# A change to a kernel

A Trainium2 kernel in raw Bass. Each change is traced through the code before it is run; then its result is given, and at the end why.

## The inputs

From the reference program:

~~~python
D_MODEL = 1024
BATCH = 1
SEQ = 1024
DEPTH = 1
DEC_BATCH = 8
DEC_SEQ = 1
PAST_LEN = 4096
PAGE_SIZE = 128
N_HEADS = 8
HEAD_DIM = 64
ATT_DIM = N_HEADS * HEAD_DIM
CONV_DIM = D_MODEL - ATT_DIM
CONV_GROUPS = 8
CONV_WIDTH = 3
Q_BLOCK = 128
EPS = 1e-6
SB_BIAS_INIT = -8.0
PROJ_WIDTHS = (CONV_DIM, CONV_DIM, CONV_DIM, CONV_DIM, ATT_DIM, ATT_DIM, ATT_DIM, ATT_DIM)
PROJ_DIM = 4 * CONV_DIM + 4 * ATT_DIM
kernel_name = "hymba_shortconv_stickbreaking_decode_step"
_drawn_inputs = setup_inputs
def setup_inputs(seed: int = 0) -> dict:
    key = jax.random.key(seed)
    ks = jax.random.split(key, 20)
    n_pages = PAST_LEN // PAGE_SIZE
    n_used = DEC_BATCH * n_pages
    n_pool = n_used + max(1, n_used // 4)
    f32 = jnp.float32
    D = D_MODEL
    page_table = jax.random.permutation(ks[0], n_pool)[:n_used].reshape(DEC_BATCH, n_pages).astype(jnp.int32)
    return {
        "x_prompt": jax.random.normal(ks[1], (BATCH, SEQ, D), f32),
        "x_sample": jax.random.normal(ks[2], (DEC_BATCH, DEC_SEQ, D), f32),
        "c_prompt": jax.random.normal(ks[3], (BATCH, D), f32),
        "c_sample": jax.random.normal(ks[4], (DEC_BATCH, D), f32),
        "cache_k": jax.random.normal(ks[5], (DEPTH, n_pool, PAGE_SIZE, N_HEADS, HEAD_DIM), f32),
        "cache_v": jax.random.normal(ks[6], (DEPTH, n_pool, PAGE_SIZE, N_HEADS, HEAD_DIM), f32),
        "state_conv": jax.random.normal(ks[7], (DEPTH, DEC_BATCH, CONV_WIDTH - 1, CONV_DIM), f32),
        "page_table": page_table,
        "w_ada": jax.random.normal(ks[8], (DEPTH, D, 3 * D), f32) * (0.5 * D ** -0.5),
        "b_ada": jax.random.normal(ks[9], (DEPTH, 3 * D), f32) * 0.02,
        "g_pre": 1.0 + 0.01 * jax.random.normal(ks[10], (DEPTH, D), f32),
        "w_in": jax.random.normal(ks[11], (DEPTH, D, PROJ_DIM), f32) * D ** -0.5,
        "conv_w": jax.random.normal(ks[12], (DEPTH, CONV_WIDTH, CONV_DIM), f32) * CONV_WIDTH ** -0.5,
        "g_conv": 1.0 + 0.01 * jax.random.normal(ks[13], (DEPTH, CONV_DIM), f32),
        "b_sb": SB_BIAS_INIT + 0.1 * jax.random.normal(ks[17], (DEPTH, N_HEADS), f32),
        "g_attn": 1.0 + 0.01 * jax.random.normal(ks[14], (DEPTH, ATT_DIM), f32),
        "w_out": jax.random.normal(ks[15], (DEPTH, CONV_DIM + ATT_DIM, D), f32) * (CONV_DIM + ATT_DIM) ** -0.5,
        "g_post": 1.0 + 0.01 * jax.random.normal(ks[16], (DEPTH, D), f32),
    }
def setup_inputs(seed=0):
    import zlib
    import numpy as np
    out = dict(_drawn_inputs(seed))
    spreads = {}
    factors = {'g_pre': 4.568, 'g_conv': 8.0, 'b_sb': 7.991, 'g_attn': 8.0, 'g_post': 8.0}
    for name, (base, spread) in spreads.items():
        noise = np.random.default_rng([zlib.crc32(name.encode()), seed]).standard_normal(out[name].shape)
        drawn = base * np.exp(spread * noise) if base else spread * noise
        out[name] = __import__('jax').numpy.asarray(drawn.astype(out[name].dtype))
    for name, factor in factors.items():
        out[name] = (out[name] * factor).astype(out[name].dtype)
    return out
~~~

## The kernel

This version passes the check below. Parts that the changes do not touch are left out, as marked.

~~~python
from contextlib import ExitStack
import concourse.bass as bass
from concourse import mybir
F32 = mybir.dt.float32
BF16 = mybir.dt.bfloat16
F32R = mybir.dt.float32r
I32 = mybir.dt.int32
ALU = mybir.AluOpType
ACT = mybir.ActivationFunctionType
AX_X = mybir.AxisListType.X
P = 128
D = 1024
KT = D // P
SEQ = 1024
TT = SEQ // P
NB = 8
# ... lines 17 to 19 left out
HALF = 512
GROUPS = HALF // P
HD = 64
NH = 8
QC = 512
PAGES = 32
# ... lines 26 to 28 left out
CLAMP = 40.0
# ... lines 30 to 36 left out
POOL_CONSTS = 9
SLOTS = 32
ACT_SET = "natural_log_exp_and_others"
# ... lines 40 to 47 stand in the diff
UNITS = [(t, b0, nb, h) for t, b0, nb in PARTS for h in range(2)]
NU = len(UNITS)
CARRIED = [u for u, (t, b0, nb, h) in enumerate(UNITS) if t >= 4 and b0 == 0]
CARRIES = [u for u, (t, b0, nb, h) in enumerate(UNITS) if b0 > 0]
R_BA, R_GP, R_CW, R_GC, R_GA, NPAR = 0, 16, 24, 36, 40, 44
LINKS = 8
# ... lines 54 to 61 stand in the diff
def stick_breaking_mixer(nc, x_prompt, x_sample, c_prompt, c_sample, cache_k, cache_v, state_conv,
                         page_table, w_ada, b_ada, g_pre, w_in, conv_w, g_conv, b_sb, g_attn, w_out,
# ... lines 64 to 66 left out
    with ctx:
# ... lines 68 to 70 left out
        def sem(name):
            return ctx.enter_context(nc.semaphore(name))
        hT = sb("hT", [P, KT, NTP])
# ... lines 74 to 86 left out
        oT = sb("oT", [P, SEQ])
# ... lines 88 to 97 left out
        qsP = sb("qsP", [P, HALF])
        qb = sb("qb", [P, 2, HALF])
        prod = sb("prod", [P, 2, 2 * HALF])
        zd = sb("zd", [P, 2, NH, PAGES])
        zb = sb("zb", [P, NH * PAGES])
        zx = sb("zx", [P, NH * PAGES])
        spd = sb("spd", [P, NH * PAGES])
        keep = sb("keep", [P, NH, PAGES])
        apad = sb("apad", [P, NH, PAGES])
        om = sb("om", [P, HALF])
# ... lines 108 to 111 left out
        e32 = sb("e32", [P, 32])
# ... lines 113 to 116 left out
        ones = sb("ones", [P, P])
# ... lines 118 to 123 left out
        mods = sb("mods", [P, 2 * KT, 9])
# ... lines 125 to 127 left out
        kring = ring[:, 0:4096].rearrange("p (s j c) -> p s j c", s=4, j=2)
        vring = ring[:, 4096:8192].rearrange("p (s j c) -> p s j c", s=4, j=2)
# ... lines 130 to 138 stand in the diff
        x_in = [sem(f"x_in{i}") for i in range(2)]
        ada_full = [sem(f"ada_full{i}") for i in range(2)]
        w_full = [sem(f"w_full{i}") for i in range(2)]
        k_full = [sem(f"k_full{i}") for i in range(4)]
# ... lines 143 to 152 left out
        qs_ps = sem("qs_ps"); qs_copied = sem("qs_copied")
        gate_ps = sem("gate_ps"); gate_step = sem("gate_step"); ssa_zero = sem("ssa_zero")
# ... lines 155 to 161 stand in the diff
        lwT_full = sem("lwT_full"); last_ready = sem("last_ready")
# ... lines 163 to 169 stand in the diff
        s_sig = sem("s_sig"); s_neg = sem("s_neg")
        ob_ready = sem("ob_ready"); bconv_ready = sem("bconv_ready"); sq_done = sem("sq_done")
        group_done = sem("group_done")
        kout = sem("kout"); vout = sem("vout"); out_done = sem("out_done")
        wo_full = [sem(f"wo_full{k}") for k in range(KT)]; xr_full = [sem(f"xr_full{i}") for i in range(4)]
# ... lines 175 to 183 left out
        xs = bcb[0:NB, 0:D]
        cnat = gcb[0:9, 0:D]
# ... lines 186 to 192 stand in the diff
        def wo(k):
            early = {WO_ORDER[0]: qT[:, :], WO_ORDER[1]: sp[:, :, :].rearrange("p h c -> p (h c)"),
# ... lines 195 to 200 left out
        sA, sB = prod[0:NB, 0, :], prod[0:NB, 1, :]
        def yo(t):
            return (ub if t % 2 else oT)[:, 0:D]
# ... lines 204 to 220 left out
        def _(sp_e):
# ... lines 222 to 260 left out
            sp_e.wait_ge(qs_ps, 1)
            def pair_numbers(seq, r):
                _, numbers = nc.values_load_multi_w_load_instructions(
                    pages[0:1, bass.ds(seq * PAGES + (PAGES - 2 - r), 2)], engines=[mybir.EngineType.SP],
                    min_val=0, max_val=cache_k.shape[1] - 1)
                return numbers
            def load_pair(dst, cache, numbers, full):
                for j in range(2):
                    src = cache[0][bass.ds(numbers[1 - j], 1)].rearrange("a p h d -> (a p) (h d)")
                    sp_e.dma_start(dst[:, j, :], src).then_inc(full, 16)
# ... lines 271 to 276 stand in the diff
                    sp_e.wait_ge(v_used, used)
                load_pair(vring[:, rr % 4], cache_v, numbers, v_full[rr % 4])
            def load_quad(g, first, t):
                parity, quad = quad_of(t)
                if quad is not None and not (first and parity == 1):
# ... lines 282 to 307 stand in the diff
                    load_v(NB - 1, rr, NQUAD * (NB - 1) + rr // 2 - 1)
            sp_e.wait_ge(z_full, NU * GROUPS)
            load_wo(WO_ORDER[0])
            sp_e.wait_ge(scan_done, NU * GROUPS)
# ... lines 312 to 318 left out
            sp_e.wait_ge(prod_ready, 32 * GROUPS)
# ... lines 320 to 329 left out
            sp_e.wait_ge(ms_free, MS * GROUPS)
            sp_e.wait_ge(pj_free, PJ * GROUPS)
            sp_e.dma_start(k_sample.rearrange("a b l h d -> (a b l) (h d)"), kS[:, :]).then_inc(out_done, 16)
            sp_e.dma_start(v_sample.rearrange("a b l h d -> (a b l) (h d)"), vS[:, :]).then_inc(out_done, 16)
            y_v = y_prompt.rearrange("b (t p) d -> t (b p) d", p=P)
            for t in range(TT):
# ... lines 336 to 340 left out
                else:
                    sp_e.dma_start(y_v[t][:, 0:HALF], yo(t)[:, 0:HALF]).then_inc(y_out[t % 2], 16)
                    sp_e.wait_ge(y_ready, TT + 1)
                    sp_e.dma_start(y_v[t][:, HALF:D], yo(t)[:, HALF:D]).then_inc(y_out[t % 2], 16)
                if t + 4 <= TT:
                    load_residual(t + 4)
                if t == TT - 2:
# ... lines 348 to 350 left out
                    sp_e.dma_start(conv_sample[0, :, 1, :], om[0:NB, :]).then_inc(out_done, 16)
                    sp_e.dma_start(conv_prompt[0, 0], qb[0:2, 0, :]).then_inc(out_done, 16)
            sp_e.wait_ge(out_done, 16 * 6)
            sp_e.wait_ge(kout, 16 * GROUPS)
# ... lines 355 to 358 left out
        def _(pool):
# ... lines 360 to 376 left out
            def decode_scores(g, k, first):
                pool.wait_ge(red_done, 32 * g + 16 * (k + 1))
                if not (first and k == 0):
                    pool.wait_ge(d_a, 2 * g + k)
                pool.tensor_tensor(zb[:, :].rearrange("p (h r) -> p h r", h=NH), zd[:, k],
                                   bsb[:, :].unsqueeze(2).to_broadcast([P, NH, PAGES]), ALU.add).then_inc(d_zb, 1)
            def decode_softplus(g, k):
                pool.wait_ge(d_ln, 2 * g + k + 1)
                pool.wait_ge(d_rise, 2 * g + k + 1)
                pool.tensor_tensor(spd[:, :], spd[:, :], zx[:, :], ALU.add).then_inc(d_sp, 1)
            def silu_min(g, k):
                pool.wait_ge(s_ln, 2 * g + k + 1)
                pool.wait_ge(s_neg, 2 * g + k + 1)
                pool.tensor_tensor(tmp[:, :], neg[:, :], tmp[:, :], ALU.add).then_inc(s_min, 1)
            def silu_mul(g, k):
                pool.wait_ge(s_sig, 2 * g + k + 1)
                pool.tensor_tensor((gab if k else gcb)[:, :], (gab if k else gcb)[:, :], tmp[:, :], ALU.mult)\
# ... lines 394 to 416 stand in the diff
            pool.wait_ge(ss_var, 1)
            pool.tensor_tensor(rs[:, 0:16], ss[:, 0:16], half[:, 0:16], ALU.pow).then_inc(ss_rstd, 1)
# ... lines 419 to 429 left out
        def _(act):
            def run(out, in_, func, done, **kw):
                nc.scalar.activation(out, in_, func, **kw).then_inc(done, 1)
# ... lines 433 to 449 left out
            run(tmp[0:NB, 0:D], xs, ACT.Square, ssq, accum_out=ss[0:NB, TT:TT + 1])
            def ada_copy(n):
                act.wait_ge(ada_ps, n + 1)
                run(ada_cols(HALF * n, HALF), ps[:, PJB + n % 2, :], ACT.Copy, ada_copied)
            for n in range(2):
                ada_copy(n)
            for n in range(0, 2 * KT, 2):
                if n in ADA_AT:
                    ada_copy(2 + ADA_AT.index(n))
                act.wait_ge(xT_full, n + 1)
# ... lines 460 to 465 stand in the diff
            def load_w(g, s):
                act.dma_start(wsl[:, s % 2, :, :], w_v[PART[s]][bass.ds(g, 1)].rearrange("a p k c -> (a p) k c"))\
                    .then_inc(w_full[s % 2], 16)
            def evac(g, first, last, m):
# ... lines 470 to 487 left out
                else:
                    s, c = (m - 9) // 3, (m - 9) % 3
                    buf, off = ((gcb, 0), (gab, 0), (hcb, 0), (ub, 2), (bcb, 0))[s]
                    if m == 9 and not first:
                        act.wait_ge(group_done, g)
                    run(buf[:, off + CH * c:off + CH * (c + 1)], src[:, 0:CH], ACT.Copy, pj_free)
            def silu_step(g, k, step):
                if step == 0:
                    act.wait_ge(pj_free, PJ * g + (15 if k else 12))
                    if k:
                        act.wait_ge(silu_done, 2 * g + 1)
                    run(tmp[:, :], (gab if k else gcb)[:, :], ACT.Abs, s_abs)
                    run(neg[:, :], (gab if k else gcb)[:, :], ACT.Relu, s_neg, scale=-1.0)
                elif step == 1:
                    act.wait_ge(s_abs, 2 * g + k + 1)
                    run(tmp[:, :], tmp[:, :], ACT.Exp, s_exp, scale=-1.0)
                else:
                    act.wait_ge(s_exp, 2 * g + k + 1)
                    run(tmp[:, :], tmp[:, :], ACT.Ln, s_ln, bias=1.0)
# ... lines 507 to 517 stand in the diff
                    act.wait_ge(v_used, 16 * g + NQUAD * k)
                run(apad[:, :, :], zb[:, :].rearrange("p (h r) -> p h r", h=NH), ACT.Exp, d_a)
            def weights(g, u, first):
                act.wait_ge(lwT_full, NU * g + u + 1)
                if not (first and u < 4):
                    act.wait_ge(pv_done, NU * g + u - 3)
                run(av[:, u % 4, 0:P * UNITS[u][2]], ps[:, Z + u % 3, 0:P * UNITS[u][2]], ACT.Exp, a_ready)
            def body(g, first, last):
                act.preload_act_table_set(ACT_SET)
                for t in range(SLOTS + 1):
                    u = t - 8
                    if 0 <= u < NU:
                        lo, head = first_col(u), UNITS[u][3]
                        act.wait_ge(zc_ready, NU * g + u + 1)
                        if not (first and u < 2):
                            act.wait_ge(lw_ready, NU * g + u - 1)
                        run(rise[:, u % 2, lo:QC], ps[:, Z + u % 3, 0:QC - lo], ACT.Relu, rise_ready,
                            bias=bsh[:, bass.ds(2 * g + head, 1)])
                        z = sp[:, u % 2, lo:QC]
                        run(z, zc[:, u % 3, lo:QC], ACT.Exp, exp_done)
                        act.wait_ge(exp_done, NU * g + u + 1)
                        run(ps[:, Z + u % 3, 0:QC - lo], z, ACT.Ln, ln_done, bias=1.0)
                    if u >= 1:
                        weights(g, u - 1, first)
# ... lines 542 to 567 stand in the diff
                run(gab[:, 0:SEQ], hcb[:, 0:SEQ], ACT.Square, sq_done)
            run_groups(act, body, last_differs=True)
            act.wait_ge(ss_rstd, 1)
            for n in range(OUT_UNITS):
                t, j = divmod(n, 2)
                half_cols = slice(HALF * j, HALF * (j + 1))
                if n == LAST_PV + 1:
                    act.wait_ge(e_w, 1)
                    run(tmp[:, 0:64], tmp[:, 64:128], ACT.Square, e_exp)
# ... lines 577 to 595 left out
        def _(v):
# ... lines 597 to 601 left out
            v.memset(ones[:, :], 1.0).then_inc(dve_const, 1)
            v.memset(minus1, -1.0).then_inc(dve_const, 1)
            v.memset(cT, 0.0).then_inc(dve_const, 1)
# ... lines 605 to 608 left out
            v.memset(rise[:, :, QC:QC + 1], 0.0).then_inc(dve_const, 1)
# ... lines 610 to 619 left out
            v.scalar_tensor_tensor(cwk, cnat, 0.0, cwk, ALU.min, ALU.subtract).then_inc(c_w, 1)
            v.wait_ge(c_act, 4)
            v.tensor_tensor(cwk, cnat, cwk, ALU.mult).then_inc(c_silu, 1)
            v.wait_ge(cT_full, 1)
            v.tensor_copy(cT[:, :, 0:9], ps[:, MB, 0:9 * KT].rearrange("p (k c) -> p k c", k=KT)).then_inc(cT_copied, 1)
            v.wait_ge(par_full, 1)
            v.tensor_copy(par[:, :], ps[:, DB, 0:NPAR]).then_inc(par_copied, 1)
# ... lines 627 to 629 left out
            v.tensor_scalar(ss[:, 0:TT], ss[:, 0:TT], 1.0 / D, EPS, ALU.mult, ALU.add).then_inc(var_ready, 1)
# ... lines 631 to 633 left out
            for t in range(TT):
                v.tensor_scalar(xy[:, t, :], xy[:, t, :], rs[:, t:t + 1], None, ALU.mult).then_inc(x_scaled, 1)
            v.tensor_scalar(xs, xs, rs[0:NB, TT:TT + 1], None, ALU.mult).then_inc(x_scaled, 1)
            for n in range(1, 2 * KT, 2):
                v.wait_ge(xT_full, n + 1)
                v.tensor_copy(hT[:, n // 2, HALF:SEQ], ps[:, n % 4, :]).then_inc(xT_dve, 1)
            v.wait_ge(xT_full, 2 * KT + 1)
# ... lines 641 to 648 left out
            v.wait_ge(xT_act, KT)
            v.wait_ge(xT_sdve, 1)
            link(v.tensor_tensor(hT[:, :, SEQ:NT], hT[:, :, SEQ:NT], mods[:, KT:, 1:9], ALU.mult))
            v.tensor_tensor(hT[:, :, SEQ:NT], hT[:, :, SEQ:NT], mods[:, 0:KT, 1:9], ALU.add).then_inc(h_ready, 1)
            for c in range(3):
                cols = slice(CH * c, min(CH * (c + 1), SEQ))
                for k in range(KT):
                    v.tensor_scalar(hT[:, k, cols], hT[:, k, cols], mods[:, KT + k, 0:1], mods[:, k, 0:1],
                                    ALU.mult, ALU.add).then_inc(h_ready, 1)
            link(v.tensor_scalar(bsh[:, :], bsb[:, :], -CLAMP, None, ALU.add))
            PRO = links[0]
            def gates(n):
# ... lines 661 to 665 left out
                v.tensor_tensor(gps[:, cols], ps[0:NB, DB, :], bb[0:NB, cols], ALU.add).then_inc(gate_step, 1)
                v.wait_ge(gate_step, gs + 1)
                v.tensor_tensor(gps[:, cols], gps[:, cols], gp[0:NB, cols], ALU.mult).then_inc(gate_step, 1)
                v.wait_ge(gate_step, gs + 2)
                v.wait_ge(gate_ps, 2 * n + 2)
                v.tensor_tensor(bb[:, cols], ps[:, DB, :], bb[:, cols], ALU.add).then_inc(gate_step, 1)
                v.wait_ge(gate_step, gs + 3)
                v.tensor_tensor(gp[:, cols], gp[:, cols], bb[:, cols], ALU.mult)
# ... lines 674 to 696 stand in the diff
                    tot = ps[:, MB, 256:512]
                    lk(v.tensor_tensor_scan(tot, keep[:, :, :].rearrange("p h r -> p (h r)"), tot, 0.0, ALU.mult, ALU.add))
                    zbh = zb[:, :].rearrange("p (h r) -> p h r", h=NH)
                    lk(v.tensor_tensor(zbh[:, :, 1:PAGES], tot.rearrange("p (h r) -> p h r", h=NH)[:, :, 0:PAGES - 1],
                                       zbh[:, :, 1:PAGES], ALU.add))
                    v.tensor_tensor(zb[:, :], ps[:, MB, 0:256], zb[:, :], ALU.add).then_inc(ms_free, 1)
                def own_heads(parity):
                    seq = 2 * g - parity
                    v.wait_ge(v_used, NQUAD * (seq + 1))
                    v.tensor_tensor(om[:, :].rearrange("p (h d) -> p h d", h=NH),
                                    ps[:, DB, :].rearrange("p (h d) -> p h d", h=NH),
                                    e32[:, 0:NH].unsqueeze(2).to_broadcast([P, NH, HD]), ALU.mult).then_inc(d_om, 1)
                def own_heads_copy(parity):
# ... lines 710 to 717 stand in the diff
                        log_weights(g, u - 1, first)
                    if u >= 0 and u % 2 == 0:
# ... lines 720 to 759 stand in the diff
                v.wait_ge(silu_done, 2 * g + 2)
                v.scalar_tensor_tensor(yT[:, bass.ds(GROUPS + g, 1), :].rearrange("p a s -> p (a s)"), oT[:, :],
                                       par[:, bass.ds(R_GA + g, 1)], gab[:, 0:SEQ], ALU.mult, ALU.mult)
                v.tensor_tensor_scan(last2[:, ::-1], naught[:, ::-1], ub[:, SEQ:SEQ + 2][:, ::-1], 0.0, ALU.mult, ALU.add)\
                    .then_inc(last_ready, 1)
                v.wait_ge(last_ready, g + 1)
                v.tensor_copy(tail[:, bass.ds(g, 1), :].rearrange("p a s -> p (a s)"), last2[:, :])
                v.tensor_copy(samp[:, 0, bass.ds(g, 1), :].rearrange("p a s -> p (a s)"), ub[:, 2 + SEQ:2 + NT])
                v.tensor_copy(samp[:, 2, bass.ds(g, 1), :].rearrange("p a s -> p (a s)"), gcb[:, SEQ:NT])
                v.tensor_copy(samp[:, 3, bass.ds(g, 1), :].rearrange("p a s -> p (a s)"), gab[:, SEQ:NT])
                v.wait_ge(pj_free, PJ * g + 24)
                v.tensor_copy(samp[:, 1, bass.ds(g, 1), :].rearrange("p a s -> p (a s)"), bcb[:, SEQ:NT])
                v.tensor_tensor(hcb[:, 0:SEQ], hcb[:, 0:SEQ], bcb[:, 0:SEQ], ALU.mult).then_inc(bconv_ready, 1)
# ... lines 773 to 778 left out
                v.tensor_tensor(ssa[:, :], ssa[:, :], gab[:, 0:SEQ], ALU.add).then_inc(group_done, 1)
                v.wait_ge(group_done, g + 1)
                assert links[0] == LINKS, links
            def reduce_pair(g, t):
                v.wait_ge(prod_ready, 32 * g + t + 1)
                r = 2 * (t % 16)
                v.tensor_reduce(zd[:, t // 16, :, r:r + 2],
                                prod[:, t % 2].rearrange("p (j h d) -> p h j d", j=2, h=NH), AX_X, ALU.add)\
                    .then_inc(red_done, 1)
            def clamp(g, u, first):
                lo, h = first_col(u), UNITS[u][3]
                v.wait_ge(z_full, NU * g + u + 1)
                if not (first and u < 3):
                    v.wait_ge(lwT_full, NU * g + u - 2)
                v.tensor_scalar(zc[:, u % 3, lo:QC], ps[:, Z + u % 3, 0:QC - lo],
                                bsb[:, bass.ds(2 * g + h, 1)], CLAMP, ALU.add, ALU.min).then_inc(zc_ready, 1)
            def log_weights(g, u, first):
# ... lines 796 to 798 left out
                v.wait_ge(rise_ready, NU * g + u + 1)
                v.wait_ge(ln_done, NU * g + u + 1)
                start, sums = 0.0, ps[:, Z + u % 3, 0:QC - lo]
# ... lines 802 to 804 left out
                v.tensor_tensor_scan(back(sums), back(rise[:, par_, lo + 1:QC + 1]), back(sums),
                                     start, ALU.add, ALU.add).then_inc(scan_done, 1)
                v.wait_ge(scan_done, NU * g + u + 1)
                if u in CARRIES:
                    v.tensor_scalar(carry[:, h:h + 1], sums[:, 0:1], rise[:, par_, 0:1], None, ALU.add)\
# ... lines 810 to 822 stand in the diff
            def lk(ins):
                link(ins, base)
            v.wait_ge(ss_ps, 1)
            v.tensor_scalar(ss[:, 0:16], ps[:, MB, 0:16], 1.0 / HALF, EPS, ALU.mult, ALU.add).then_inc(ss_var, 1)
            def last_sequence():
                v.wait_ge(v_used, NQUAD * NB)
                v.tensor_tensor(om[:, :].rearrange("p (h d) -> p h d", h=NH), ps[:, DB, :].rearrange("p (h d) -> p h d", h=NH),
                                e32[:, 0:NH].unsqueeze(2).to_broadcast([P, NH, HD]), ALU.mult).then_inc(d_om, 1)
            def decode_rows():
                v.wait_ge(d_oT, NB)
                v.tensor_copy(osT[:, :, NB - 1:NB], ps[:, DB, 0:GROUPS].unsqueeze(2)).then_inc(d_free, 1)
# ... lines 834 to 846 left out
                v.tensor_tensor(blk(6), blk(4), samp[:, 2], ALU.mult).then_inc(e_ysT, 1)
                v.tensor_tensor(blk(7), blk(5), samp[:, 3], ALU.mult).then_inc(e_ysT, 1)
                v.wait_ge(conv_ps, 1)
                lk(v.tensor_copy(om[0:NB, :], ps[0:NB, DB, :]))
                v.tensor_copy(qb[0:2, 0, :], ps[0:2, MB, :]).then_inc(conv_sb, 1)
# ... lines 852 to 855 left out
            def sample_mix():
# ... lines 857 to 859 left out
                v.scalar_tensor_tensor(sA, sB, rs[0:NB, 17:18], sA, ALU.mult, ALU.add).then_inc(s_mix, 1)
# ... lines 861 to 863 left out
            def sample_out():
# ... lines 865 to 867 left out
                v.tensor_tensor(sA, sA, kring[0:NB, TT % 4].rearrange("p j c -> p (j c)"), ALU.add).then_inc(ys_ready, 1)
            v.wait_ge(ss_rstd, 1)
            for n in range(OUT_UNITS):
# ... lines 871 to 883 left out
                v.scalar_tensor_tensor(mm_(t)[:, half_cols], ps[:, 2 * (n % 3) + 1, :], rs[:, 8 + t:9 + t],
                                       ma(t)[:, half_cols], ALU.mult, ALU.add).then_inc(m_ready, 1)
# ... lines 886 to 904 left out
        def _(pe):
            def mm(out, l, r, start, stop):
                return nc.tensor.matmul(out, l, r, start=start, stop=stop, skip_group_check=True)
# ... lines 908 to 925 left out
            def ada(n):
                if n >= 2:
                    pe.wait_ge(ada_copied, n - 1)
                strips(PJB + n % 2, lambda k: cT[:, k, :], n).then_inc(ada_ps, 1)
# ... lines 930 to 947 left out
            for k in range(2 * KT):
                last = mm(ps[:, MB, 256 + 9 * k:265 + 9 * k], ada_cols(P * k, P), e32[:, 0:9], True, True)
# ... lines 950 to 952 left out
            strips(DB, lambda k: hT[:, k, SEQ:NTP], 4).then_inc(qs_ps, 1)
            pe.wait_ge(ada_copied, 4)
            def gate_strips(n):
# ... lines 956 to 962 stand in the diff
                mm(ps[0:NB, DB, :], e32[:, 1:9], ada_cols(2048 + HALF * n, HALF), True, True).then_inc(gate_ps, 1)
                pe.wait_ge(gate_step, 3 * n + 1)
                mm(ps[:, DB, :], e32[:, 0:1].to_broadcast([P, P]), ada_cols(2048 + HALF * n, HALF), True, True)\
                    .then_inc(gate_ps, 1)
            def body(g, first, last_):
                def project(m, part, chunk, ks=range(KT)):
                    if first and part == Q_:
                        pe.wait_ge(h_ready, 1 + KT * (chunk + 1))
# ... lines 971 to 980 left out
                def values(m):
# ... lines 982 to 984 left out
                    if m < 8:
                        for j in range(4):
                            for k in range(KT):
                                t = 4 * (m - 6) + j
                                last = mm(ps[:, PJB + m % 2, P * j:P * (j + 1)], hT[:, k, P * t:P * (t + 1)],
                                          wsl[:, V_ % 2, k, :], k == 0, k == KT - 1)
                    else:
                        for k in range(KT):
                            last = mm(ps[0:NB, PJB + m % 2, 0:P], hT[:, k, SEQ:NT], wsl[:, V_ % 2, k, :], k == 0, k == KT - 1)
                    last.then_inc(pj_full, 1)
# ... lines 995 to 1004 stand in the diff
                    mm(ps[:, MB, 0:256], ntri[:, :].bitcast(F32), spd[:, :], True, True)
                    mm(ps[:, MB, 256:512], nones[:, :].bitcast(F32), spd[:, :], True, True).then_inc(ms_full, 1)
                def page_values(t):
                    parity, quad = quad_of(t)
                    if quad is None or (first and parity == 1):
                        return
                    value_quad(2 * g - parity, quad)
                def own_heads_T(parity):
                    pe.wait_ge(d_om, 2 * g - parity + 1)
                    heads_T(2 * g - parity)
                def scores(u):
# ... lines 1016 to 1018 left out
                    if not (first and u < 2):
                        pe.wait_ge(a_ready, NU * g + u - 1)
# ... lines 1021 to 1031 left out
                def turn(u):
                    lo, nb = first_col(u), UNITS[u][2]
                    pe.wait_ge(lw_ready, NU * g + u + 1)
# ... lines 1035 to 1038 left out
                def outputs(u):
                    t, b0, nb, _ = UNITS[u]
                    pe.wait_ge(a_ready, NU * g + u + 2)
                    if u == 0:
                        pe.wait_ge(pj_free, PJ * g + 8)
                        if not first:
                            pe.wait_ge(ob_ready, g)
                    if u == 8:
                        pe.wait_ge(o_free, g + 1)
                    cols = slice(P * (t % 4), P * (t % 4 + 1))
                    for j in range(nb):
                        for h in range(2):
# ... lines 1051 to 1053 left out
                            if j == nb - 1:
                                o.then_inc(pv_done, 1)
                def key_rows(n):
                    misc_ready(M_KN0 + n)
                    if n < 2:
                        for j in range(4):
                            last = nc.tensor.transpose(ps[:, MB, P * j:P * (j + 1)],
                                                       kT[:, P * (4 * n + j):P * (4 * n + j + 1)], ident[:, :])
                    else:
                        last = nc.tensor.transpose(ps[0:NB, MB, 0:P], kT[:, SEQ:NT], ident[:, :])
                    last.then_inc(ms_full, 1)
                for t in range(8):
                    if t < 3:
                        project(t, Q_, t)
                    elif t < 6:
# ... lines 1069 to 1076 stand in the diff
                        gate_sums(0)
                    page_values(t)
                values(8)
                for t in range(8, SLOTS + 2):
                    u = t - 8
                    if u < NU and u % 2 == 0:
# ... lines 1083 to 1086 left out
                    if u < NU:
                        m, ks = 9 + u // 2, KS[u % 2]
                    else:
                        m, ks = 21 + u - NU, (range(0, 4), range(4, KT))
                    project(m, GC_ + (m - 9) // 3, (m - 9) % 3, ks[0])
# ... lines 1092 to 1108 stand in the diff
                own_heads_T(0)
                cumulate(1)
            def value_quad(seq, quad):
                if quad == 0:
                    pe.wait_ge(d_a, seq + 1)
                    if not (isinstance(seq, int) and seq == 0):
# ... lines 1115 to 1117 left out
                for j in range(4):
                    rr = 2 * quad + j // 2
                    last = mm(ps[32 * j:32 * j + NH, DB, :], apad[:, :, 4 * quad + j], vring[:, rr % 4, j % 2, :],
# ... lines 1121 to 1164 left out
            pe.wait_ge(group_done, GROUPS - 1)
            for n in range(3):
                if n == 1:
                    pe.wait_ge(ob_ready, GROUPS)
# ... lines 1169 to 1171 left out
            pe.wait_ge(group_done, GROUPS)
            pe.wait_ge(ms_free, MS * GROUPS)
# ... lines 1174 to 1215 left out
~~~

## The check

Each version is built for the chip and then run in the instruction-level simulator with its race detector on. The run must end, and the outputs must be finite and agree with the reference within bounds. A version can fail by a data race, a semaphore race, a deadlock, NaN or inf, wrong values, a read of memory that it has not written, or a refusal by the build. The simulator fills memory that was never written with NaN and refuses most reads of bytes that still belong to an earlier tile.

## Change 1, to the kernel above

~~~diff
--- before.py
+++ after.py
@@ -40,8 +40,8 @@
 Q_, K_, V_, GC_, GA_, HC_, CC_, BC_ = range(8)
 PART = [4, 5, 6, 3, 7, 0, 2, 1]
 PJ = 24
-MS = 7
-M_QB0, M_KN0, M_KN1, M_KNS, M_QB1, M_CUM0, M_CUM1 = range(MS)
+MS = 5
+M_KN0, M_KN1, M_KNS, M_CUM0, M_CUM1 = range(MS)
 PARTS = [(t, 0, t + 1) for t in range(4)]
 for t in range(4, TT):
     PARTS += [(t, t - 3, 4), (t, 0, t - 3)]
@@ -54,8 +54,13 @@
 KS = ((range(0, 1), range(1, 2)), (range(2, 6), range(6, 8)))
 def first_col(u):
     return QC - P * UNITS[u][2]
+def pairs_at(slot):
+    if slot < 8:
+        return (2 * slot, 2 * slot + 1)
+    i = slot - 8
+    return () if i % 3 == 2 else (16 + i - i // 3,)
 def quad_of(slot):
-    for parity, slots in ((1, (1, 3, 5, 7, 8, 10, 12, 14)), (0, (22, 24, 26, 28, 30, 31, 32, 33))):
+    for parity, slots in ((1, (1, 2, 4, 6, 7, 8, 10, 12)), (0, (18, 20, 22, 24, 26, 28, 30, 32))):
         if slot in slots:
             return parity, slots.index(slot)
     return 0, None
@@ -130,9 +135,9 @@
         ada_slot = [ring[:, 4096 * i:4096 * (i + 1)].rearrange("p (k c) -> p k c", k=KT) for i in range(2)]
         yT = xy
         kN = oT[:, :].rearrange("p (t c) -> p t c", t=TT)
-        qsel = om
         gps = rows[0:NB, :]
         kS, vS = rows[32:32 + NB, 0:HALF], rows[32:32 + NB, HALF:D]
+        q_rows = nc.dram_tensor("q_rows", (NB, HALF), F32, kind="Internal").ap()
         ps = ctx.enter_context(nc.psum_tensor("ps", [P, 8, HALF], F32))
         Z, OB, PJB, DB, MB = 0, 3, 4, 6, 7
         c_in = sem("c_in"); small_in = sem("small_in"); gate_in = sem("gate_in")
@@ -155,7 +160,7 @@
         step_dve = sem("step_dve")
         pj_full = sem("pj_full"); pj_free = sem("pj_free")
         ms_full = sem("ms_full"); ms_free = sem("ms_free")
-        qsel_ready = sem("qsel_ready")
+        q_out = sem("q_out"); q_full = [sem(f"q_full{k}") for k in range(2)]
         z_full = sem("z_full"); zc_ready = sem("zc_ready"); exp_done = sem("exp_done")
         ln_done = sem("ln_done"); rise_ready = sem("rise_ready")
         scan_done = sem("scan_done"); carry_ready = sem("carry_ready"); lw_ready = sem("lw_ready")
@@ -163,7 +168,7 @@
         a_ready = sem("a_ready"); pv_done = sem("pv_done")
         o_free = sem("o_free")
         prod_ready = sem("prod_ready"); red_done = sem("red_done")
-        d_zx = sem("d_zx"); d_exp = sem("d_exp"); d_ln = sem("d_ln"); d_sp = sem("d_sp")
+        d_abs = sem("d_abs"); d_exp = sem("d_exp"); d_ln = sem("d_ln"); d_sp = sem("d_sp")
         d_zb = sem("d_zb"); d_rise = sem("d_rise"); d_a = sem("d_a")
         d_om = sem("d_om"); d_oT = sem("d_oT"); d_free = sem("d_free")
         s_abs = sem("s_abs"); s_exp = sem("s_exp"); s_ln = sem("s_ln"); s_min = sem("s_min"); silu_done = sem("silu_done")
@@ -186,7 +191,7 @@
         cwk = gab[0:9, 0:D]
         parN = qb[0:NPAR, 0, 0:P]
         stN = qb[0:2 * NB, 1, :].rearrange("p (r c) -> p r c", c=P)
-        cT = zb[:, :].rearrange("p (k c) -> p k c", k=KT)
+        cT = apad[:, :, :]
         bb = ub[:, 2:2 + D]
         adaA = prod[:, :, :].rearrange("p a b -> p (a b)")
         adaB = ssa[:, :]
@@ -271,6 +276,8 @@
             wo_v = w_out.rearrange("a (k p) n -> k p (a n)", p=P)
             def load_wo(k):
                 sp_e.dma_start(wo(k), wo_v[k]).then_inc(wo_full[k], 16)
+            def load_q(g, k):
+                sp_e.dma_start(qb[:, k, :], q_rows[bass.ds(2 * g + k, 1), :].to_broadcast([P, HALF])).then_inc(q_full[k], 16)
             def load_v(seq, rr, used):
                 numbers = pair_numbers(seq, 2 * rr)
                 if used is not None:
@@ -282,26 +289,38 @@
                     for rr in (2 * quad, 2 * quad + 1):
                         load_v(2 * g - parity, rr, None if first and quad < 2 else 16 * g - 8 * parity + quad - 1)
             def body(g, first, last):
+                if not first:
+                    sp_e.wait_ge(prod_ready, 32 * g - 16)
+                    load_q(g, 0)
                 for t in range(SLOTS):
-                    numbers = pair_numbers(2 * g + t // 16, 2 * (t % 16))
-                    if not (first and t < 4):
-                        sp_e.wait_ge(prod_ready, 32 * g + t - 3)
-                    load_pair(kring[:, t % 4], cache_k, numbers, k_full[t % 4])
+                    for p in pairs_at(t):
+                        numbers = pair_numbers(2 * g + p // 16, 2 * (p % 16))
+                        if not (first and p < 4):
+                            sp_e.wait_ge(prod_ready, 32 * g + p - 3)
+                        load_pair(kring[:, p % 4], cache_k, numbers, k_full[p % 4])
+                    if first and t == 1:
+                        sp_e.wait_ge(qs_copied, 2)
+                        sp_e.dma_start(q_rows, qsP[0:NB, :]).then_inc(q_out, 16)
+                        sp_e.wait_ge(q_out, 16)
+                        load_q(g, 0)
+                        load_q(g, 1)
+                    if not first and t == 3:
+                        sp_e.wait_ge(prod_ready, 32 * g)
+                        load_q(g, 1)
                     if first and t == 5:
                         load_ada(7, ada_v[5])
-                    if first and t == 22:
+                    if first and t == 18:
                         sp_e.wait_ge(ada_ps, 6)
                     load_quad(g, first, t)
-                    if t == 12:
+                    if t == 10:
                         sp_e.wait_ge(pj_free, PJ * g + 8)
                         sp_e.dma_start(v_prompt.rearrange("a b (t p) (g h) d -> g (a b) p t (h d)", p=P, g=GROUPS)[
                             bass.ds(g, 1)].rearrange("a b p t c -> (a b p) t c"), vN[:, :, :]).then_inc(vout, 16)
-                    if t == 13:
+                    if t == 12:
                         sp_e.wait_ge(ms_free, MS * g + M_KN1 + 1)
                         sp_e.dma_start(k_prompt.rearrange("a b (t p) (g h) d -> g (a b) p t (h d)", p=P, g=GROUPS)[
                             bass.ds(g, 1)].rearrange("a b p t c -> (a b p) t c"), kN[:, :, :]).then_inc(kout, 16)
                 load_quad(g, first, SLOTS)
-                load_quad(g, first, SLOTS + 1)
             run_groups(sp_e, body)
             def last_values(rrs):
                 for rr in rrs:
@@ -394,23 +413,23 @@
                     .then_inc(silu_done, 1)
             def body(g, first, last):
                 for t in range(SLOTS):
-                    if t % 16 == 0:
-                        pool.wait_ge(ms_free, MS * g + (M_QB1 if t else M_QB0) + 1)
-                    pool.wait_ge(k_full[t % 4], 32 * (8 * g + t // 4 + 1))
-                    if not (first and t < 2):
-                        pool.wait_ge(red_done, 32 * g + t - 1)
-                    pool.tensor_tensor(
-                        prod[:, t % 2].rearrange("p (j c) -> p j c", j=2), kring[:, t % 4],
-                        qb[:, t // 16].unsqueeze(1).to_broadcast([P, 2, HALF]), ALU.mult).then_inc(prod_ready, 1)
-                    if t == 17:
+                    for p in pairs_at(t):
+                        if p % 16 == 0:
+                            pool.wait_ge(q_full[p // 16], 16 * g + 16)
+                        pool.wait_ge(k_full[p % 4], 32 * (8 * g + p // 4 + 1))
+                        if not (first and p < 2):
+                            pool.wait_ge(red_done, 32 * g + p - 1)
+                        pool.tensor_tensor(
+                            prod[:, p % 2].rearrange("p (j c) -> p j c", j=2), kring[:, p % 4],
+                            qb[:, p // 16].unsqueeze(1).to_broadcast([P, 2, HALF]), ALU.mult).then_inc(prod_ready, 1)
+                    if t == 9:
                         decode_scores(g, 0, first)
-                        silu_min(g, 0)
-                    if t == 18:
+                    if t == 10:
                         decode_softplus(g, 0)
-                    if t in (19, 25):
-                        silu_mul(g, t // 25)
-                    if t == 23:
-                        silu_min(g, 1)
+                    if t in (19, 28):
+                        silu_min(g, t // 28)
+                    if t in (22, 31):
+                        silu_mul(g, t // 31)
                 decode_scores(g, 1, first)
                 decode_softplus(g, 1)
             run_groups(pool, body)
@@ -460,6 +479,8 @@
                 run(hT[:, n // 2, 0:HALF], ps[:, n % 4, :], ACT.Copy, xT_act)
             act.wait_ge(qs_ps, 1)
             run(qsP[:, :], ps[:, DB, :], ACT.Copy, qs_copied, scale=HD ** -0.5)
+            act.wait_ge(qs_ps, 2)
+            run(qsP[0:NB, :], ps[0:NB, DB, :], ACT.Copy, qs_copied)
             def gate_strips(n):
                 act.wait_ge(ada_ps, 5 + n)
                 run(ada_cols(HALF * (4 + n), HALF), ps[:, DB, :], ACT.Copy, ada_copied)
@@ -507,11 +528,26 @@
             def silu_end(g, k):
                 act.wait_ge(s_min, 2 * g + k + 1)
                 run(tmp[:, :], tmp[:, :], ACT.Exp, s_sig, scale=-1.0)
-            def decode_ln(g, k):
-                act.wait_ge(d_zx, 2 * g + k + 1)
-                run(zx[:, :], zx[:, :], ACT.Exp, d_exp)
+            def decode_logs(g, k):
+                act.wait_ge(d_zb, 2 * g + k + 1)
+                run(zx[:, :], zb[:, :], ACT.Abs, d_abs)
+                run(spd[:, :], zb[:, :], ACT.Relu, d_rise)
+                act.wait_ge(d_abs, 2 * g + k + 1)
+                run(zx[:, :], zx[:, :], ACT.Exp, d_exp, scale=-1.0)
                 act.wait_ge(d_exp, 2 * g + k + 1)
                 run(zx[:, :], zx[:, :], ACT.Ln, d_ln, bias=1.0)
+            def key_rows_copy(g, n, first):
+                act.wait_ge(ms_full, MS * g + M_KN0 + n + 1)
+                if n == 0 and not first:
+                    act.wait_ge(group_done, g)
+                if n < 2:
+                    run(kN[:, 4 * n:4 * (n + 1), :], ps[:, MB, :].rearrange("p (t c) -> p t c", t=4), ACT.Copy, ms_free)
+                else:
+                    run(kS[:, bass.ds(g * P, P)], ps[0:NB, MB, 0:P], ACT.Copy, ms_free)
+            def out_copy(g):
+                act.wait_ge(pv_done, NU * g + 8)
+                act.wait_ge(kout, 16 * (g + 1))
+                run(oT[:, 0:QC], ps[:, OB, :], ACT.Copy, o_free)
             def decode_a(g, k, first):
                 act.wait_ge(ms_free, MS * g + (M_CUM1 if k else M_CUM0) + 1)
                 if not (first and k == 0):
@@ -542,26 +578,33 @@
                     if t < 8:
                         evac(g, first, last, t)
                         if t == 7:
+                            key_rows_copy(g, 0, first)
                             evac(g, first, last, 8)
+                            key_rows_copy(g, 1, first)
                     elif t < SLOTS and u % 2 == 1:
                         evac(g, first, last, 9 + u // 2)
                     if first and t in (4, 10):
                         gate_strips(t // 10)
-                    if t in (14, 15, 16):
-                        silu_step(g, 0, t - 14)
-                    if t in (20, 21, 22):
-                        silu_step(g, 1, t - 20)
-                    if t in (18, 24):
-                        silu_end(g, int(t == 24))
-                    if t == 17:
-                        decode_ln(g, 0)
+                    if t == 9:
+                        key_rows_copy(g, 2, first)
                     if t == 19:
+                        out_copy(g)
+                    if t in (16, 17, 18):
+                        silu_step(g, 0, t - 16)
+                    if t in (23, 24, 25):
+                        silu_step(g, 1, t - 23)
+                    if t in (21, 30):
+                        silu_end(g, t // 30)
+                    if t == 10:
+                        decode_logs(g, 0)
+                    if t == 16:
                         decode_a(g, 0, first)
                 evac(g, first, last, 21)
-                decode_ln(g, 1)
+                decode_logs(g, 1)
                 evac(g, first, last, 22)
                 evac(g, first, last, 23)
                 decode_a(g, 1, first)
+                act.wait_ge(o_free, g + 1)
                 act.wait_ge(ob_ready, g + 1)
                 run(tmp[:, 0:SEQ], oT[:, :], ACT.Square, sq_done)
                 act.wait_ge(bconv_ready, g + 1)
@@ -674,23 +717,11 @@
                 if n == 1:
                     v.memset(ssa[:, :], 0.0).then_inc(ssa_zero, 1)
                     v.wait_ge(ssa_zero, 1)
-            def seq_q(g, k):
-                if k == 0 and isinstance(g, int):
-                    v.wait_ge(qs_copied, 1)
-                v.tensor_scalar(qsel[:, :], qsP[:, :], e32[:, bass.ds(2 * g + k, 1)], None, ALU.mult)\
-                    .then_inc(qsel_ready, 1)
-            def seq_q_copy(g, k):
-                v.wait_ge(ms_full, MS * g + (M_QB1 if k else M_QB0) + 1)
-                v.tensor_copy(qb[:, k, :], ps[:, MB, :]).then_inc(ms_free, 1)
             def body(g, first, last):
                 links[0] = 0
                 base = PRO + g * LINKS
                 def lk(ins):
                     link(ins, base)
-                def decode_clamp(k):
-                    v.wait_ge(d_zb, 2 * g + k + 1)
-                    v.tensor_scalar(spd[:, :], zb[:, :], CLAMP, 0.0, ALU.subtract, ALU.max).then_inc(d_rise, 1)
-                    v.tensor_scalar(zx[:, :], zb[:, :], CLAMP, None, ALU.min).then_inc(d_zx, 1)
                 def decode_log_weights(k):
                     v.wait_ge(ms_full, MS * g + (M_CUM1 if k else M_CUM0) + 1)
                     v.wait_ge(d_sp, 2 * g + k + 1)
@@ -710,8 +741,6 @@
                     seq = 2 * g - parity
                     v.wait_ge(d_oT, seq + 1)
                     v.tensor_copy(osT[:, :, bass.ds(seq, 1)], ps[:, DB, 0:GROUPS].unsqueeze(2)).then_inc(d_free, 1)
-                seq_q(g, 0)
-                seq_q_copy(g, 0)
                 for t in range(SLOTS):
                     u = t - 8
                     if u >= 1:
@@ -720,40 +749,24 @@
                         clamp(g, u, first)
                         clamp(g, u + 1, first)
                     if t > 0:
-                        reduce_pair(g, t - 1)
-                    if t == 18:
-                        out_copy(g, 0)
+                        for p in pairs_at(t - 1):
+                            reduce_pair(g, p)
                     if first and t in (6, 12):
                         gates(t // 12)
-                    if t in (8, 9):
-                        v.wait_ge(ms_full, MS * g + M_KN0 + t - 8 + 1)
-                        v.tensor_copy(kN[:, 4 * (t - 8):4 * (t - 7), :],
-                                      ps[:, MB, :].rearrange("p (t c) -> p t c", t=4)).then_inc(ms_free, 1)
-                    if t == 10:
-                        v.wait_ge(ms_full, MS * g + M_KNS + 1)
-                        v.tensor_copy(kS[:, bass.ds(g * P, P)], ps[0:NB, MB, 0:P]).then_inc(ms_free, 1)
-                    if t == 11:
-                        seq_q(g, 1)
-                    if t == 13:
-                        seq_q_copy(g, 1)
+                    if t == 14:
+                        decode_log_weights(0)
+                        if not first:
+                            own_heads(1)
                     if t == 16 and not first:
-                        own_heads(1)
-                    if t == 17:
-                        if not first:
-                            own_heads_copy(1)
-                        decode_clamp(0)
-                    if t == 19:
-                        decode_log_weights(0)
+                        own_heads_copy(1)
                 log_weights(g, NU - 1, first)
-                reduce_pair(g, SLOTS - 1)
-                decode_clamp(1)
                 v.wait_ge(pj_free, PJ * g + 21)
                 lk(v.tensor_tensor(ub[:, 2:2 + NT], ub[:, 2:2 + NT], hcb[:, :], ALU.mult))
                 tap = lambda w: par[:, bass.ds(R_CW + 4 * w + g, 1)]
                 lk(v.tensor_scalar(hcb[:, 0:SEQ], ub[:, 2:2 + SEQ], tap(2), None, ALU.mult))
                 lk(v.scalar_tensor_tensor(hcb[:, 0:SEQ], ub[:, 1:1 + SEQ], tap(1), hcb[:, 0:SEQ], ALU.mult, ALU.add))
                 lk(v.scalar_tensor_tensor(hcb[:, 0:SEQ], ub[:, 0:SEQ], tap(0), hcb[:, 0:SEQ], ALU.mult, ALU.add))
-                out_copy(g, 1)
+                out_copy(g)
                 own_heads(0)
                 own_heads_copy(0)
                 decode_log_weights(1)
@@ -810,13 +823,11 @@
                         .then_inc(carry_ready, 1)
                 v.tensor_tensor(zc[:, u % 3, lo:QC], zc[:, u % 3, lo:QC], sums, ALU.subtract)\
                     .then_inc(lw_ready, 1)
-            def out_copy(g, c):
-                v.wait_ge(pv_done, NU * g + (8 if c == 0 else NU))
-                if c == 0:
-                    v.wait_ge(kout, 16 * (g + 1))
-                v.tensor_copy(oT[:, QC * c:QC * (c + 1)], ps[:, OB, :]).then_inc(o_free if c == 0 else ob_ready, 1)
-                if c == 1:
-                    v.wait_ge(ob_ready, g + 1)
+            def out_copy(g):
+                v.wait_ge(pv_done, NU * (g + 1))
+                v.wait_ge(o_free, g + 1)
+                v.tensor_copy(oT[:, QC:2 * QC], ps[:, OB, :]).then_inc(ob_ready, 1)
+                v.wait_ge(ob_ready, g + 1)
             run_groups(v, body)
             links[0] = 0
             base = PRO + GROUPS * LINKS
@@ -956,7 +967,7 @@
                 if n:
                     pe.wait_ge(gate_step, 3)
                 else:
-                    pe.wait_ge(qs_copied, 1)
+                    pe.wait_ge(qs_copied, 2)
                 strips(DB, lambda k: cT[:, k, :], 5 + 2 * n).then_inc(ada_ps, 1)
             def gate_sums(n):
                 pe.wait_ge(ada_copied, 5 + n)
@@ -995,10 +1006,9 @@
                 def misc_ready(n):
                     if not (first and n == 0):
                         pe.wait_ge(ms_free, MS * g + n)
-                def spread_q(k):
-                    misc_ready(M_QB1 if k else M_QB0)
-                    pe.wait_ge(qsel_ready, 2 * g + k + 1)
-                    mm(ps[:, MB, :], ones[:, :], qsel[:, :], True, True).then_inc(ms_full, 1)
+                def query_rows():
+                    pe.wait_ge(qs_copied, 1)
+                    mm(ps[0:NB, DB, :], e32[:, 0:NB], qsP[:, :], True, True).then_inc(qs_ps, 1)
                 def cumulate(k):
                     misc_ready(M_CUM1 if k else M_CUM0)
                     pe.wait_ge(d_sp, 2 * g + k + 1)
@@ -1069,8 +1079,10 @@
                         project(t, K_, t - 3)
                     else:
                         values(t)
-                    if t == 2:
-                        spread_q(0)
+                    if first and t == 0:
+                        query_rows()
+                    if t in (6, 7):
+                        key_rows(t - 6)
                     if first and t == 4:
                         gate_strips(0)
                     if first and t == 6:
@@ -1092,17 +1104,15 @@
                     if 1 <= u <= NU:
                         turn(u - 1)
                     project(m, GC_ + (m - 9) // 3, (m - 9) % 3, ks[1])
-                    if t == 19:
+                    if t == 12:
                         cumulate(0)
-                    if t in (8, 9, 10):
-                        key_rows(t - 8)
+                    if t == 8:
+                        key_rows(2)
                     if first and t == 9:
                         gate_strips(1)
                     if first and t == 12:
                         gate_sums(1)
-                    if t == 12:
-                        spread_q(1)
-                    if t == 17 and not first:
+                    if t == 15 and not first:
                         own_heads_T(1)
                 outputs(NU - 2)
                 project(23, BC_, 2)
~~~

### Trace

1. Hunks in order.
   - MB uses per group drop from 7 to 5 (`M_KN0..M_CUM1`).
   - `pairs_at` is new, and `quad_of` gets new slots.
   - `qsel` goes and the DRAM tensor `q_rows` comes. The semaphores `q_out`, `q_full[2]` and `d_abs` are new; `qsel_ready` and `d_zx` go.
   - `cT` moves from `zb` to `apad`.
   - SP gets `load_q`, pair loads through `pairs_at`, and moved output DMAs.
   - Pool gets new slots for products, scores and silu.
   - ACT gets a second `qsP` copy, `decode_logs`, `key_rows_copy`, `out_copy` and new slots.
   - DVE loses `seq_q`, `decode_clamp`, the key copies and half of `out_copy`.
   - PE gets `query_rows`, earlier `key_rows` and `cumulate(0)`, and own heads at 15.

2. Is every pair handled once? Slots 0..7 give 0..15. Slot 8 has i=0, giving 16; slot 9 gives 17; slot 10 gives none; slot 11 gives 16+3-1=18; slot 30 has i=22, giving 16+22-7=31; slot 31 gives none. DVE reduces `pairs_at(t - 1)` up to slot 30, so pair 31 is reduced at t=31 and dropping `reduce_pair(g, SLOTS - 1)` loses nothing.

3. Query path values. `mm(ps[0:NB, DB, :], e32[:, 0:NB], qsP...)` contracts the same product that `qsP * e32[:, seq]` with `ones` summed, one row per sequence. The scale is applied once, since the second copy has none. `load_q` broadcasts row 2g+k over 128 partitions, which equals the old `qb[:, k, :]`.

4. Query path order. PE waits `qs_copied` 1 before reading `qsP` and rewriting DB. ACT waits `qs_ps` 2 before overwriting `qsP[0:NB]`, so both the read and the earlier write are over. SP waits `qs_copied` 2, stores, waits `q_out` 16 (a full DMA count), then loads. Pool waits `q_full[k]` at 16g+16. Later groups reload `qb[0]` after `prod_ready` 32g-16 and `qb[1]` after 32g, when the previous group's readers are done.

5. Can ACT's wait for `qs_ps` 2 before its body lock up? PE issues `query_rows` at t=0 after `project(0, Q_, 0)`, which needs DVE's `h_ready` and the first weights. `h_ready` depends on `xT_act`, already posted. The printed ACT lines between this wait and the body issue no weight load, and body slots load only through hidden `evac` lines that follow projections, so the initial load must sit earlier or on another engine. Its line is left out. `project(2)` is the first that needs an ACT evacuation, and it comes after the query.

6. Aliases freed earlier. `adaA` is `prod`, now written after `q_full`, hence after PE's query. PE's adaA reads for `mods` are before the strips, and matmuls complete in program order (the Trainium skill's TensorE page). `parN` and `stN` in `qb` feed the prologue likewise. `cT` in `apad` has 8×32 columns, as before. Its last read is `gate_strips(1)` at PE t=9; ACT waits `ada_ps` 6 at t=10 and first writes `apad` at t=16. `zb`, now written by Pool at t=9, no longer holds `cT`.

7. DB in the first group: `gate_strips(0)` now waits `qs_copied` 2, closing the query copy. Page values start at t=18 after `d_a` 1; that follows `decode_log_weights(0)` on DVE t=14, behind `gates(1)` at t=12.

8. Key rows moved to t=6: is `kT` ready? `key_rows(0)` reads columns 0..511, from K chunks m=3 and 4 (at least 344 columns each, since three cover 1032). `values(6)` reuses the bank of m=4; its wait is left out, but that reuse needs `pj_free` 5. `values(7)` needs 6, covering columns up to 1031. MB itself: with first and n=0 there is no wait, yet the Q projections have waited `h_ready` up to 25, after DVE's use of `mods`.

9. Counts on `ms_free`: ACT posts 1, 2, 3, DVE posts 4, 5. PE writes use n only after `ms_free` 5g+n, so the two engines' increments are ordered by PE. ACT at t=7 runs evac 7, key copy 0, evac 8, key copy 1. PE's `key_rows(1)` needs only copy 0, and `values(8)` follows it. No cycle. SP waits 5g+2 for the key output, matching copy 1.

10. `kN` is `oT`. ACT's first write waits `group_done` g. `out_copy` waits `kout` 16(g+1) and `pv_done` 24g+8, and only then overwrites `oT[:, 0:QC]`; PE's unit 8 waits `o_free`. Does ACT blocking at t=19 stall PE before unit 6? The old DVE copy at t=18 required `outputs(6)` without log weights 10, so it lies no later than PE t=19. PE's needs there come from ACT work ahead of this copy: weights(10) is issued first. DVE waits `o_free` in its own `out_copy`, and ACT before its `Square`.

11. Softplus: relu(z) + ln(1+exp(-|z|)) is exact. ACT waits `d_zb`, then `d_abs`, then `d_exp`; Pool waits `d_ln` and `d_rise`. Is reuse of `zx` and `spd` guarded? The next `d_zb` follows `d_a`, which follows `ms_free`, `ms_full` and `d_sp`. DVE rewrites `zb` only after `d_sp`, which follows both ACT reads.

12. Decode chain at t=10: Pool's softplus needs ACT t=10; that needs weights(1), from DVE t=10 and PE t=10. DVE t=10 needs pair 17, made by Pool before its scores. PE `cumulate(0)` at 12, DVE at 14, `decode_a` at ACT 16: each is forward only.

13. Values: parity 1 ends at PE t=12, own heads run DVE 14, PE 15, DVE 16; parity 0 begins at 18 after `d_a` (ACT 16) and the DB copy (DVE 16). `apad` rewriting waits `v_used` 16g. The last slot is 32; PE runs to 33 and SP loads it with `load_quad(g, first, SLOTS)`. The first vring load waits `ada_ps` 6 at the new slot 18.

14. Silu: steps 16..18, min 19, end 21, mul 22, then 23..25, 28, 30, 31. ACT t=23 waits `silu_done` 2g+1 from Pool 22; Pool needs at most pair 25, with `red_done` 24 from DVE t=19. The indices `t // 28`, `t // 31` and `t // 30` give 0 and 1. `gab` needs m=14, evacuated at t=19.

15. Tail: `decode_scores(1)` needs `red_done` 32g+32 from DVE t=31; `decode_logs(1)` sits between evac 21 and 22, and `project(23)` needs only evac 21. The eight links remain: two decode steps of two, plus four. The removed DVE waits have replacements in steps 4, 10 and 11 and, for the key copies, in `key_rows_copy`.

16. Nothing fails. The riskiest access is `key_rows(0)` at t=6 on `kT`, with no wait of its own, closed by the bank reuse in `values(6)` as far as printed lines show. Next is the early ACT wait on `qs_ps` 2, closed by the placement of `query_rows` at t=0. A pass is forecast, with remaining doubt on hidden lines.

Verdict before the run: it passes the check (chance of passing: 80 in 100).

### Result

The version passed the check. It also gave the right result on a Trainium2 chip.

## Why change 1 passed

A near version failed with a data race:

~~~text
RaceCondition: Single-core race (core 0)
READ(zb) without proper synchronization with prior op WRITE(zb) which is Pool instruction #35, but this READ is only synchronized with Pool instructions through #32.
Prior Instruction I-5051 :  PL TensorTensor wait:S[red_done]>=16 out=[dt.float32@zb_set:[[256, 128], [1, 256]]] in=[dt.float32@zd_set:[[512, 128], [1, 256]], dt.float32@bsb_set:[[8, 128], [1, 8], [0, 32]]] op=AluOpType.add  update:S[d_zb]++1
[cut]
~~~

From that version to this one:

~~~diff
--- before.py
+++ after.py
@@ -192,5 +192,5 @@
         parN = qb[0:NPAR, 0, 0:P]
         stN = qb[0:2 * NB, 1, :].rearrange("p (r c) -> p r c", c=P)
-        cT = zb[:, :].rearrange("p (k c) -> p k c", k=KT)
+        cT = apad[:, :, :]
         bb = ub[:, 2:2 + D]
         adaA = prod[:, :, :].rearrange("p a b -> p (a b)")
~~~

The easiest place to break is the storage of `cT`. PE still reads it in `gate_strips(1)` at t=9, inside the first group.

In the near version `cT` was a view of `zb`. This change moves `decode_scores(g, 0, first)` from t=17 to t=9, and it writes `zb` after waiting only for `red_done` 16. Nothing orders that write after `gate_strips(1)`. The message names this Pool write (`wait:S[red_done]>=16`, `update:S[d_zb]++1`) against a read of `zb`. It does not print the reader, which is likely PE's `cT` read in `gate_strips(1)`; ACT's own `zb` reads wait for `d_zb`.

In the kernel before the change the write came after Pool's `ms_free` wait on `M_QB1` at t=16. PE feeds that through `spread_q(1)` at t=12, issued after the strips. The change removes that wait, and `pairs_at` moves the sixteenth reduce on DVE from t=16, behind `gates(1)`, to t=8, so `red_done` 16 no longer implies the strips either.

With `cT = apad[:, :, :]`, the first overwrite is `decode_a(g, 0, first)` on ACT at t=16. ACT's `gate_strips(1)` has already waited `ada_ps` 6 at t=10, the count posted by those strips. The rule comes from the message and the code: an early buffer's last reader must be ordered before the new owner's first write. The Trainium skill's overview says engines synchronize only through semaphores.

The trace in hindsight. The forecast was right. Step 6 decided it: it found the last `cT` read in `gate_strips(1)` at PE t=9 and the `ada_ps` 6 wait at ACT t=10 before the write at t=16. It did not say why `zb` would have raced, and step 16 ranked `key_rows(0)` and the `qs_ps` wait as riskier than this alias. Steps 5, 8 and 10 rested partly on left-out lines (weight loads, the wait in `values`, where `outputs` is issued), and step 6 on the left-out body of `ada_cols`. The passing run settles those doubts in the simulator; the reported chip run gave the right result as well.

To carry over. When a change moves the first write of a buffer earlier or drops a wait before it, look for start-up aliases of that buffer and find the semaphore that orders the alias's last reader before that write.
